# A change to a kernel

A Trainium2 kernel in raw Bass. Each change is traced through the code before it is run; then its result is given, and at the end why.

## The inputs

From the reference program:

~~~python
D_MODEL = 1024
BATCH = 1
SEQ = 512
DEPTH = 2
ROPE_THETA = 500000.0
NORM_EPS = 1e-6
Q_BLOCK = 128
NEG_INF = -1e30
MLA_HEADS = 8
MLA_Q_RANK = 256
MLA_KV_RANK = 128
MLA_NOPE_DIM = 64
MLA_ROPE_DIM = 32
MLA_V_DIM = 64
MLA_QK_DIM = MLA_NOPE_DIM + MLA_ROPE_DIM
NSA_HEADS = 8
NSA_KV_HEADS = 2
NSA_GROUP = NSA_HEADS // NSA_KV_HEADS
NSA_HEAD_DIM = 64
NSA_ROT_DIM = NSA_HEAD_DIM // 4
NSA_BRANCHES = 3
CMP_LEN = 32
CMP_STRIDE = 16
CMP_HIDDEN = 128
SLC_LEN = 64
SLC_TOPK = 16
WINDOW = 512
FORCE_SCORE = 1e6
D_MIX = MLA_HEADS * MLA_V_DIM + NSA_HEADS * NSA_HEAD_DIM
D_FF = 2816
CONV_WIDTH = 3
IN_SPLITS = (MLA_Q_RANK, MLA_KV_RANK, MLA_ROPE_DIM, NSA_HEADS * NSA_HEAD_DIM,
             NSA_BRANCHES * 2 * NSA_KV_HEADS * NSA_HEAD_DIM, NSA_HEADS * NSA_BRANCHES)
IN_COLS = sum(IN_SPLITS)
SPLIT_POINTS = tuple(int(v) for v in np.cumsum(IN_SPLITS)[:-1])
kernel_name = 'hybrid_mla_nsa_convffn'
_drawn_inputs = setup_inputs
def setup_inputs(seed: int = 0) -> dict:
    key = jax.random.key(seed)
    ks = jax.random.split(key, 20)
    def nrm(k, shape, scale):
        return jax.random.normal(k, shape, jnp.float32) * scale
    return {
        'x': nrm(ks[0], (BATCH, SEQ, D_MODEL), 1.0),
        'attn_norm': 1.0 + nrm(ks[1], (DEPTH, D_MODEL), 0.02),
        'w_in': nrm(ks[2], (DEPTH, D_MODEL, IN_COLS), D_MODEL ** -0.5),
        'mla_q_norm': 1.0 + nrm(ks[3], (DEPTH, MLA_Q_RANK), 0.02),
        'mla_kv_norm': 1.0 + nrm(ks[4], (DEPTH, MLA_KV_RANK), 0.02),
        'mla_w_uq': nrm(ks[5], (DEPTH, MLA_Q_RANK, MLA_HEADS * MLA_QK_DIM), MLA_Q_RANK ** -0.5),
        'mla_w_ukv': nrm(ks[6], (DEPTH, MLA_KV_RANK, MLA_HEADS * (MLA_NOPE_DIM + MLA_V_DIM)), MLA_KV_RANK ** -0.5),
        'nsa_gate_bias': nrm(ks[7], (DEPTH, NSA_HEADS * NSA_BRANCHES), 0.02),
        'nsa_cmp_pos': nrm(ks[8], (DEPTH, 2, CMP_LEN, NSA_HEAD_DIM), 0.1),
        'nsa_cmp_w1': nrm(ks[9], (DEPTH, 2, CMP_LEN * NSA_HEAD_DIM, CMP_HIDDEN), (CMP_LEN * NSA_HEAD_DIM) ** -0.5),
        'nsa_cmp_b1': nrm(ks[10], (DEPTH, 2, CMP_HIDDEN), 0.02),
        'nsa_cmp_w2': nrm(ks[11], (DEPTH, 2, CMP_HIDDEN, NSA_HEAD_DIM), CMP_HIDDEN ** -0.5),
        'w_out': nrm(ks[12], (DEPTH, D_MIX, D_MODEL), D_MIX ** -0.5),
        'ffn_norm': 1.0 + nrm(ks[13], (DEPTH, D_MODEL), 0.02),
        'ffn_w_up': nrm(ks[14], (DEPTH, D_MODEL, 2 * D_FF), D_MODEL ** -0.5),
        'ffn_conv_w': nrm(ks[15], (DEPTH, CONV_WIDTH, 2 * D_FF), CONV_WIDTH ** -0.5),
        'ffn_conv_b': nrm(ks[16], (DEPTH, 2 * D_FF), 0.02),
        'ffn_w_down': nrm(ks[17], (DEPTH, D_FF, D_MODEL), D_FF ** -0.5),
        'final_norm': 1.0 + nrm(ks[18], (D_MODEL,), 0.02),
    }
def setup_inputs(seed=0):
    import zlib
    import numpy as np
    out = dict(_drawn_inputs(seed))
    spreads = {}
    factors = {'attn_norm': 6.397,
     'mla_q_norm': 8.0,
     'mla_kv_norm': 8.0,
     'nsa_gate_bias': 8.0,
     'nsa_cmp_b1': 8.0,
     'ffn_conv_b': 2.718,
     'final_norm': 8.37,
     'ffn_norm': 3.126}
    for name, (base, spread) in spreads.items():
        noise = np.random.default_rng([zlib.crc32(name.encode()), seed]).standard_normal(out[name].shape)
        drawn = base * np.exp(spread * noise) if base else spread * noise
        out[name] = __import__('jax').numpy.asarray(drawn.astype(out[name].dtype))
    for name, factor in factors.items():
        out[name] = (out[name] * factor).astype(out[name].dtype)
    return out
~~~

## The kernel

This version passes the check below. Parts that the changes do not touch are left out, as marked.

~~~python
from contextlib import ExitStack
import numpy as np
import concourse.bass as bass
from concourse import mybir
F32 = mybir.dt.float32
F32R = mybir.dt.float32r
BF16 = mybir.dt.bfloat16
ALU = mybir.AluOpType
ACT = mybir.ActivationFunctionType
AX = mybir.AxisListType.X
P = 128
D = 1024
S = 512
L = 2
T = S // P
KD = D // P
# ... lines 17 to 19 left out
H = 8
QR, KVR, ROPE, NOPE, VD = 256, 128, 32, 64, 64
QK = NOPE + ROPE
# ... lines 23 to 25 left out
BR = 3
# ... lines 27 to 30 left out
DFF = 2816
FT = DFF // P
# ... lines 33 to 41 left out
LAT = 3
KP_LAST = (1, 2, 3, 0)
CMP_COLS = 2 * NCP
U_MLA = (H // 2) * T
# ... lines 46 to 55 stand in the diff
C_END = C_B1 + 2
SLOTS = 4
POS_WIN = 2
POS_UKV = POS_WIN + CH * KD // 2
POS_UQ = POS_UKV + 1
POS_CMP = POS_UQ + 2
POS_WOUT = -(-(POS_CMP + 4) // SLOTS) * SLOTS
POS_UP = POS_WOUT + KD
POS_DOWN = POS_UP + 2 * FT
POS_END = POS_DOWN + FT
PERIOD = -(-POS_END // SLOTS) * SLOTS
DOWN_TURNS = FT // SLOTS - 2
assert POS_WOUT % SLOTS == 0 and POS_UP % SLOTS == 0 and POS_DOWN % SLOTS == 0
RAW_POS = [p for p in range(POS_WIN, POS_END) if not POS_CMP + 4 <= p < POS_WOUT]
SPLIT_POS = [p for p in RAW_POS if not POS_CMP <= p < POS_CMP + 4]
MLA_POS = [POS_UKV, POS_UQ, POS_UQ + 1]
# ... lines 72 to 81 stand in the diff
    "x_done": 2 * T, "sd_done": 2 * T, "hn_done": 2 * T, "tp_done": 4 * T, "hh_done": 4 * T,
    "hl_done": 4 * T,
    "hi_done": len(SPLIT_POS), "lo_done": len(SPLIT_POS), "split_used": len(USED_POS), "cmp_used": 4,
    "win_acc": CH * (T - 1), "pj_act": CH * T // 2, "pj_dve": CH * T // 2,
# ... lines 86 to 92 stand in the diff
    "pos_ready": 1, "kcz_ready": 1, "hid_out": 1, "hid_tp": 1, "hid_in": 1, "gelu_in": 1, "gelu_exp": 1, "hid_ready": 1, "kvc_acc": 1, "kch_done": 1,
    "kvc_ready": 1, "cs_acc": G, "cs_out": G, "cs_back": 2, "cs_in": 2, "cs_max": 1, "cs_factor": 1,
    "cs_sub": 1, "cs_exp": 1, "pc_done": 1, "pc_tp": G, "pct_ready": G,
    "t0_done": 2 * FT, "conv_done": FT, "silu_done": FT, "g_done": FT,
    "gh_done": FT, "gl_done": FT, "out_acc": 2 * (T - 1),
}
CREDIT = {"out_acc": T - 1, "hn_done": 1, "lo_done": SLOTS, "split_used": SLOTS}
def at(s, l, n):
    return l * PER_LAYER[s.name] + (n + CREDIT.get(s.name, 0))
# ... lines 102 to 105 left out
    earlier = [p for p in same if p < pos]
# ... lines 107 to 109 left out
    earlier = [p for p in same if p < pos]
# ... lines 111 to 115 left out
def shape_constants():
# ... lines 117 to 121 left out
    table = np.concatenate([np.ones((NOPE, S)), np.concatenate([c, c], 1).T, np.concatenate([-s, s], 1).T], 0)
    table = table * QK ** -0.5
# ... lines 124 to 132 left out
class Steps:
    def __init__(self, per_layer):
        self.per_layer, self.base, self.n = per_layer, 0, 0
# ... lines 136 to 139 left out
    def next(self):
        self.n += 1
        return self.base + self.n
# ... lines 143 to 148 left out
def hybrid_layers(nc, a, out):
    with ExitStack() as ctx:
        def sb(name, shape, dt=F32, scope=ctx):
            return scope.enter_context(nc.sbuf_tensor(name, shape, dt))
# ... lines 153 to 159 left out
        ht_hi = sb("ht_hi", [P, KD, S], F32R)
        ht_lo = sb("ht_lo", [P, KD, S], F32R)
# ... lines 162 to 164 left out
        probs = sb("probs", [P, 3, 2, S])
# ... lines 166 to 168 left out
        table = sb("table", [P, S])
# ... lines 170 to 181 left out
        lat_sd = sb("lat_sd", [P, 2 * T])
        lat_rstd = sb("lat_rstd", [P, 2 * T])
# ... lines 184 to 190 stand in the diff
        hid_b = sb("hid_b", [P, 2])
        v_cmp = sb("v_cmp", [P, G, HD])
        cstat = sb("cstat", [P, 3, T, H])
        tmp_pool = sb("tmp_pool", [P, 2, H, ROT])
        kpe_t = sb("kpe_t", [P, 2, T, ROPE])
# ... lines 196 to 201 left out
        qm = sb("qm", [P, 8, S], F32, attn)
        km = sb("km", [P, 8, S], F32, attn)
        vm = sb("vm", [P, T, H * VD], F32, attn)
# ... lines 205 to 230 left out
        ps = ctx.enter_context(nc.psum_tensor("ps", [P, 8, S], F32))
        def sem(name):
            return ctx.enter_context(nc.semaphore(name))
# ... lines 234 to 240 left out
        lo_done = sem("lo_done")
        split_used = sem("split_used")
        cmp_used = sem("cmp_used")
        win_acc = sem("win_acc")
        pj_act = sem("pj_act")
# ... lines 246 to 251 left out
        lat_hi = sem("lat_hi")
# ... lines 253 to 258 left out
        gates_ready = sem("gates_ready")
        v_acc = sem("v_acc")
# ... lines 261 to 266 stand in the diff
        exp_done = sem("exp_done")
        p_done = sem("p_done")
# ... lines 269 to 274 left out
        it_act = sem("it_act")
        k_twice = sem("k_twice")
        it_dve = sem("it_dve")
        pos_ready = sem("pos_ready")
        kcz_ready = sem("kcz_ready")
        hid_out = sem("hid_out")
        hid_tp = sem("hid_tp")
        hid_in = sem("hid_in")
# ... lines 283 to 287 left out
        kvc_ready = sem("kvc_ready")
# ... lines 289 to 306 left out
        pj = [pj_act, pj_dve]
# ... lines 308 to 317 left out
        dve_chain = ctx.enter_context(nc.semaphore("dve_chain"))
# ... lines 319 to 330 left out
        def _(sp):
# ... lines 332 to 334 left out
            def load(l, pos, src, shape, turn=0):
# ... lines 336 to 338 left out
                else:
                    sp.wait_ge(lo_done, at(lo_done, l, back * len(SPLIT_POS) + nth(SPLIT_POS, prev) + turn))
# ... lines 341 to 385 left out
        def split(l, pos, turn=0):
            return at(lo_done, l, nth(SPLIT_POS, pos) + turn)
        def used(l, pos, turn=0):
# ... lines 389 to 403 left out
        def split_hi(act, l, pos, turn=0, turns=0):
            act.wait_ge(raw_loaded[(pos) % SLOTS], landed(l, pos, turns))
            back, prev = split_before_in_slot(pos)
            if prev in MLA_POS:
                act.wait_ge(qk_acc, at(qk_acc, l, 3 * H // 2))
            else:
                act.wait_ge(split_used, at(split_used, l, back * len(USED_POS) + nth(USED_POS, prev) + turn))
            for d, r, (d0, d1), (r0, r1) in pieces_map(pos):
                last = nc.scalar.activation(d(w_hi)[:, :, d0:d1], r(raw)[:, :, r0:r1], ACT.Copy)
            last.then_inc(hi_done, 1)
        def split_lo(dve, l, pos, turn=0):
            dve.wait_ge(hi_done, at(hi_done, l, nth(SPLIT_POS, pos) + turn))
            for d, r, (d0, d1), (r0, r1) in pieces_map(pos):
                last = nc.vector.tensor_tensor(d(w_lo)[:, :, d0:d1], r(raw)[:, :, r0:r1],
                                               d(w_hi)[:, :, d0:d1].bitcast(F32), ALU.subtract)
            last.then_inc(lo_done, 1)
# ... lines 420 to 422 left out
        def unit(u):
            i, n = ORDER[u % T], u // T
            if u < U_MLA:
                return i, n, 0
            n -= U_MLA // T
            return i, H // 2 + n // 2, n % 2
# ... lines 429 to 441 left out
        def _(pool):
            ch = Steps(2 * (T + T * BR) + 3)
            tt = nc.gpsimd.tensor_tensor
# ... lines 445 to 454 left out
            for l in range(L):
# ... lines 456 to 525 left out
                tt(sc3, sc3, wide(1), ALU.mult).then_inc(pc_done, 1)
                pool.wait_ge(pc_done, at(pc_done, l, 1))
                twice(1)
                pool.wait_ge(t_done, at(t_done, l, U))
# ... lines 530 to 536 left out
        def _(act):
            act.dma_start(ident[:, :], a["c_ident"]).then_inc(ident_loaded, 16)
            act.dma_start(causal[:, S - P:S], a["c_causal"]).then_inc(const_loaded, 16)
            for tile, name in consts[1:]:
                act.dma_start(tile[tuple(slice(None) for _ in tile.shape)], a[name]).then_inc(const_loaded, 16)
            ch = Steps(2 * T + 1)
            activate = nc.scalar.activation
            def norm_stats(l, w, t):
# ... lines 545 to 547 left out
                act.wait_ge(act_chain, ch.next())
                activate(sd[:, t:t + 1], ms[:, t:t + 1], ACT.Sqrt, bias=eps[:, :]).then_inc(sd_done, 1)
# ... lines 550 to 556 left out
            for l in range(L):
# ... lines 558 to 588 left out
                act.wait_ge(act_chain, ch.next())
                activate(lat_sd[:, :], lat_ms[:, :], ACT.Sqrt, bias=eps[:, :]).then_inc(lat_sq, 1)
# ... lines 591 to 593 left out
                split_hi(act, l, POS_UKV)
                evac_chunk(2)
                split_hi(act, l, POS_UQ)
                for n in range(3):
# ... lines 598 to 618 stand in the diff
                    for s in range(2):
                        row = probs[:, u % 3, s, 0:n]
                        last = activate(row, row, ACT.Exp, scale=-1.0,
                                        bias=nmax[:, u % 4, s:s + 1], accum_out=rsum[:, u % 4, s:s + 1])
                    last.then_inc(exp_done, 1)
                def evac_pt(u):
                    n = (unit(u)[0] + 1) * P
                    act.wait_ge(t_done, at(t_done, l, u + 1))
                    if u >= 4:
                        act.wait_ge(pv_done, at(pv_done, l, u // 2 - 1))
                    b, q = n // P, (n // P - 1) % 2 * P
                    activate(pt_half(u)[:, :, 0:b, q:q + P], ps[:, 4:6, 0:n].rearrange("p a (b q) -> p a b q", q=P),
                             ACT.Copy).then_inc(pt_done, 1)
                def evac_out(pair, bank):
                    act.wait_ge(pv_done, at(pv_done, l, pair_done(pair)))
                    activate(ht_hi[:, pair, :], ps[:, bank, :], ACT.Copy).then_inc(oh_done, 1)
                def item_hi(n):
                    kind, i = ITEMS[n]
                    act.wait_ge(it_tp, at(it_tp, l, n + 1))
                    for e in range(2):
                        own = halves(e)[0]
                        if kind == "k":
                            ins = activate(ks[own, 2 * (2 * i + e), :], ps[own, 7, :], ACT.Copy)
                        elif kind == "q":
                            ins = activate(qs[own, 2 * i + e, :], ps[own, 7, :], ACT.Copy, scale=HD ** -0.5)
                        else:
                            tok = ps[own, 7, :].rearrange("p (c m two) -> p two m c", two=2, m=MT // 2)
                            for part in range(2):
                                ins = activate(kst[i][0:HD, part * MT // 2:(part + 1) * MT // 2, e * NC:(e + 1) * NC],
# ... lines 648 to 658 stand in the diff
                        act.wait_ge(gate_in, at(gate_in, l, 1))
                        activate(gates[:, :, :], gate_e[:, :, :], ACT.Exp, scale=-1.0).then_inc(gate_exp, 1)
                    if LAG <= s < U_MLA + LAG and (s - LAG) % T == T - 1:
                        evac_out((s - LAG) // T, 6)
# ... lines 663 to 670 stand in the diff
                        act.wait_ge(cmp_used, at(cmp_used, l, 4))
                        activate(hid_rows, ps[:, 7, 0:CHID], ACT.Copy).then_inc(hid_out, 1)
                    if s == HIDT_STEP + 1:
                        act.wait_ge(gelu_in, at(gelu_in, l, 1))
                        activate(gelu_t, gelu_t, ACT.Exp, scale=-2.0 * (2.0 / np.pi) ** 0.5).then_inc(gelu_exp, 1)
                    if s == KVC_STEP:
# ... lines 677 to 680 left out
                    if s in CS_STEP:
                        g = CS_STEP.index(s)
                        act.wait_ge(cs_acc, at(cs_acc, l, g + 1))
                        activate(cs_t[g], ps[:, 7, :], ACT.Copy).then_inc(cs_out, 1)
                    if s == CS_MAX_STEP + 1:
                        act.wait_ge(cs_sub, at(cs_sub, l, 1))
                        activate(scp, scp, ACT.Exp).then_inc(cs_exp, 1)
                    if s in PC_STEP:
# ... lines 689 to 697 stand in the diff
                norm_hi(l, 1, 0)
                norm_stats(l, 1, 2)
                norm_hi(l, 1, 1)
                split_hi(act, l, POS_UP)
                norm_stats(l, 1, 3)
                norm_hi(l, 1, 2)
                split_hi(act, l, POS_UP + 1)
# ... lines 705 to 707 left out
                def up_tail(f, fl, pos_turn):
# ... lines 709 to 715 left out
                    activate(silu[:, fl, :], conv[:, fl, 0, :], ACT.Silu).then_inc(silu_done, 1)
# ... lines 717 to 722 left out
                def g_split_hi(k, n, turn=0):
                    act.wait_ge(g_done, at(g_done, l, min(n + 1, FT) + turn))
                    if n >= 2:
                        act.wait_ge(split_used, used(l, POS_DOWN + n - 2, turn))
# ... lines 727 to 746 left out
            for t in range(T):
                act.wait_ge(x_done, at(x_done, L, t + 1))
                ins = activate(ps[:, 2 * t:2 * t + 2, :], x[:, t, :].rearrange("p (a n) -> p a n", a=2), ACT.Square,
                               scale=D ** -0.5, accum_out=ms[:, t:t + 1])
                ins.then_inc(act_chain, 1)
                act.wait_ge(act_chain, L * ch.per_layer + t + 1)
                activate(sd[:, t:t + 1], ms[:, t:t + 1], ACT.Sqrt, bias=eps[:, :]).then_inc(sd_done, 1)
        @block.vector
        def _(dve):
# ... lines 756 to 762 stand in the diff
            v.memset(eps[:, :], EPS).then_inc(const_ready, 1)
            v.memset(ps[:, :, :], 0.0).then_inc(const_ready, 1)
            v.memset(causal[:, 0:S - P], 0.0).then_inc(const_ready, 1)
            def norm_rows(l, w, t, final=False):
                dve.wait_ge(sd_done, at(sd_done, l, w * T + t + 1))
                v.reciprocal(rstd[:, t:t + 1], sd[:, t:t + 1]).then_inc(dve_chain, 1)
                dve.wait_ge(dve_chain, ch.next())
# ... lines 770 to 776 left out
                stt(out=hn[:, t % 2, :], in0=x[:, t, :], scalar=rstd[:, t:t + 1], in1=norm_g[:, :], op0=ALU.mult,
                    op1=ALU.mult).then_inc(hn_done, 1)
# ... lines 779 to 784 left out
            def add_x(l, w, t):
# ... lines 786 to 792 left out
                tt(xt, xt, ps[:, 2 * t:2 * t + 2, :], ALU.add).then_inc(x_done, 1)
            for l in range(L):
# ... lines 795 to 811 left out
                def evac_chunk(c):
                    for t in range(1, T, 2):
                        if t < T - 1:
                            dve.wait_ge(win_acc, at(win_acc, l, c * (T - 1) + t + 1))
                        else:
                            dve.wait_ge(split_used, used(l, POS_WIN + (c + 1) * KD // 2 - 1))
# ... lines 818 to 832 left out
                tt(kpe_t[:, 1, :, :].rearrange("p t (a b) -> p t a b", a=2),
                           kp.rearrange("p t (a b) -> p t a b", a=2)[:, :, ::-1, :], rs, ALU.mult).then_inc(dve_chain, 1)
                dve.wait_ge(dve_chain, ch.next())
                twice = lambda n: kpe_t[:, n, :, :].unsqueeze(2).broadcast_to([P, T, 2, ROPE])
                tt(kpe_r[:, :, :, :], twice(0), twice(1), ALU.add).then_inc(kpe_ready, 1)
                dve.wait_ge(lat_sq, at(lat_sq, l, 1))
                v.reciprocal(lat_rstd[:, :], lat_sd[:, :]).then_inc(dve_chain, 1)
                dve.wait_ge(dve_chain, ch.next())
# ... lines 841 to 854 left out
                split_lo(dve, l, POS_UQ)
                for n in range(3):
                    dve.wait_ge(lat_hi, at(lat_hi, l, n + 1))
                    tt(ht_lo[:, LAT + n, :], ps[:, n, :], ht_hi[:, LAT + n, :].bitcast(F32), ALU.subtract)\
                        .then_inc(lat_lo, 1)
                split_lo(dve, l, POS_UQ + 1)
# ... lines 861 to 869 stand in the diff
                    if u >= 3:
                        dve.wait_ge(t_done, at(t_done, l, u - 2))
                    sc = score_banks(u)
                    for s in range(2):
                        last = v.tensor_tensor_reduce(probs[:, u % 3, s, 0:n], sc[:, s, :], causal[:, S - n:S], -1.0, -NEG,
                                                      ALU.add, ALU.min, nmax[:, u % 4, s:s + 1])
                    last.then_inc(max_done, 1)
                def scale_probs(u):
                    n = (unit(u)[0] + 1) * P
# ... lines 879 to 895 stand in the diff
                    tt(ht_lo[:, pair, :], ps[:, bank, :], ht_hi[:, pair, :].bitcast(F32), ALU.subtract)\
                        .then_inc(ol_done, 1)
                def item_lo(n):
                    kind, i = ITEMS[n]
                    dve.wait_ge(it_act, at(it_act, l, n + 1))
# ... lines 901 to 913 left out
                    ins.then_inc(it_dve, 1)
# ... lines 915 to 922 left out
                def cs_scale():
                    dve.wait_ge(cs_exp, at(cs_exp, l, 1))
                    v.tensor_reduce(st(1), sc3, AX, ALU.add).then_inc(dve_chain, 1)
                    dve.wait_ge(dve_chain, ch.next())
                    v.reciprocal(st(2), st(1)).then_inc(dve_chain, 1)
                    dve.wait_ge(dve_chain, ch.next())
                    tt(cstat[:, 0, :, :], cstat[:, 2, :, :], gates[:, :, 0:H * BR:BR], ALU.mult).then_inc(dve_chain, 1)
                    dve.wait_ge(dve_chain, ch.next())
                    tt(cstat[:, 1, :, :], cstat[:, 0, :, :],
                       rowok[:, :].unsqueeze(2).broadcast_to([P, T, H]), ALU.mult).then_inc(cs_factor, 1)
# ... lines 933 to 938 stand in the diff
                        dve.wait_ge(hid_tp, at(hid_tp, l, 1))
                        pos = ps[:, 7, 0:2 * CMP_COLS].rearrange("p (a c) -> p a c", a=2)[:, :, 2 * NC]
                        tt(hid_b[:, :], pos, cols[:, C_B1:C_B1 + 2], ALU.add).then_inc(dve_chain, 1)
                        dve.wait_ge(dve_chain, ch.next())
# ... lines 943 to 947 left out
                        last.then_inc(hid_in, 1)
                    if s == HIDT_STEP + 2:
                        dve.wait_ge(gelu_exp, at(gelu_exp, l, 1))
                        v.tensor_scalar(gelu_t, gelu_t, 1.0, None, ALU.add).then_inc(dve_chain, 1)
                        dve.wait_ge(dve_chain, ch.next())
                        v.reciprocal(gelu_t, gelu_t).then_inc(dve_chain, 1)
                        dve.wait_ge(dve_chain, ch.next())
                        tt(hid_flat, hid_flat, gelu_t, ALU.mult).then_inc(hid_ready, 1)
                    if s == KVC_STEP + 1:
                        dve.wait_ge(kch_done, at(kch_done, l, 1))
                        tt(kc_lo[:, :, :], ps[:, 7, S - G * NCP:S].rearrange("p (g c) -> p g c", g=G),
                           kc_hi[:, :, :].bitcast(F32), ALU.subtract)
                        v.tensor_copy(v_cmp[:, :, :], ps[:, 7, 0:G * HD].rearrange("p (g c) -> p g c", g=G))\
# ... lines 961 to 970 stand in the diff
                        cs_scale()
                    if s == 3:
                        dve.wait_ge(gate_exp, at(gate_exp, l, 1))
                        v.tensor_scalar(gates[:, :, :], gates[:, :, :], 1.0, None, ALU.add).then_inc(dve_chain, 1)
                        dve.wait_ge(dve_chain, ch.next())
                        v.reciprocal(gates[:, :, :], gates[:, :, :]).then_inc(gates_ready, 1)
                    if LAG <= s < U_MLA + LAG and (s - LAG) % T == T - 1:
                        out_lo((s - LAG) // T, 6)
# ... lines 979 to 987 stand in the diff
                add_x(l, 1, 1)
                norm_rows(l, 1, 1)
# ... lines 990 to 993 left out
                split_lo(dve, l, POS_UP)
# ... lines 995 to 1001 left out
                def up_tail(f, fl, turn):
                    for tap in (1, 0):
                        for uv in range(2):
                            if tap == 1:
                                dve.wait_ge(t0_done, at(t0_done, l, turn + 2 * fl + uv + 1))
# ... lines 1007 to 1010 left out
                        if tap == 1:
                            ins.then_inc(dve_chain, 1)
                            dve.wait_ge(dve_chain, ch.next())
                    ins.then_inc(conv_done, 1)
                    dve.wait_ge(silu_done, at(silu_done, l, turn // 2 + fl + 1))
                    dve.wait_ge(conv_done, at(conv_done, l, turn // 2 + fl + 1))
                    tt(g_all[:, bass.ds(f, 1), :], silu[:, fl, :].unsqueeze(1), conv[:, fl, 1, :].unsqueeze(1),
                       ALU.mult).then_inc(g_done, 1)
# ... lines 1019 to 1025 left out
                def g_split_lo(k, n, turn=0):
                    dve.wait_ge(gh_done, at(gh_done, l, n + 1 + turn))
# ... lines 1028 to 1052 left out
        def _(pe):
            mm = nc.tensor.matmul
            def mm3(o, lhs, rhs, start, stop):
                mm(o, lhs[0], rhs[0], start=start, stop=False)
                mm(o, lhs[0], rhs[1], start=False, stop=False)
                return mm(o, lhs[1], rhs[0], start=False, stop=stop)
# ... lines 1059 to 1069 left out
            for l in range(L):
# ... lines 1071 to 1091 left out
                def win_piece(c, n):
                    pos = POS_WIN + c * KD // 2 + n
                    kp = KP_LAST[n] if c == CH - 1 else n
                    pe.wait_ge(lo_done, split(l, pos))
                    w = [wslot(b, pos, [2, CW]) for b in (w_hi, w_lo)]
                    for kk in range(2):
                        k = 2 * kp + kk
                        first, final = n + kk == 0, n == KD // 2 - 1 and kk == 1
                        for t in range(T):
                            if first and c >= 2:
                                pe.wait_ge(pj[t % 2], at(pj[t % 2], l, (c - 2) * T // 2 + t // 2 + 1))
# ... lines 1103 to 1128 left out
                for n in range(3):
                    pe.wait_ge(pj[n % 2], at(pj[n % 2], l, 2 * T // 2 + n // 2 + 1))
# ... lines 1131 to 1142 left out
                ukv = [b[:, POS_UKV % SLOTS, :] for b in (w_hi, w_lo)]
                uq = [[b[:, (POS_UQ + k) % SLOTS, :].rearrange("p (h c) -> p h c", h=H) for b in (w_hi, w_lo)]
                      for k in range(2)]
                lat = lambda n, c: [ht_hi[:, LAT + n, c], ht_lo[:, LAT + n, c]]
                every = slice(0, S)
                def queries(h, bank):
                    for k in range(2):
                        last = mm3(ps[:, bank, :], [uq[k][0][:, h, :], uq[k][1][:, h, :]], lat(1 + k, every), k == 0, k == 1)
                    last.then_inc(qk_acc, 1)
                def keys(pair, bank):
                    c = slice(2 * pair * NOPE, 2 * (pair + 1) * NOPE)
                    mm3(ps[:, bank, :], [w[:, c] for w in ukv], lat(0, every), True, True).then_inc(qk_acc, 1)
# ... lines 1155 to 1168 stand in the diff
                    qt = slice(i * P, (i + 1) * P)
                    if u >= 2:
                        pe.wait_ge(max_done, at(max_done, l, u - 1))
# ... lines 1172 to 1178 stand in the diff
                            c = 4 * (h // GROUP) + 2 * branch
                            one_bank = 2 * n <= S
# ... lines 1181 to 1184 left out
                def turn(u):
                    i = unit(u)[0]
                    pe.wait_ge(p_done, at(p_done, l, u + 1))
                    if u >= 1:
                        pe.wait_ge(pt_done, at(pt_done, l, u))
                    for s in range(2):
                        for b in range(i + 1):
                            last = nc.tensor.transpose(ps[:, 4 + s, b * P:(b + 1) * P],
                                                       probs[:, u % 3, s, b * P:(b + 1) * P], ident[:, :])
                    last.then_inc(t_done, 1)
                def values(u):
                    _, pair, branch = unit(u)
                    n, q0 = half_blocks(u), (half_blocks(u) - 2) * P
                    pe.wait_ge(pt_done, at(pt_done, l, u + 1))
                    r = pair - H // 2
                    bank = 6 if r < 0 else 6 + r % 2
                    first = u % T == 1 and branch == 0
                    if first and pair > 0:
                        if r >= 2:
                            pe.wait_ge(ol_done, at(ol_done, l, pair - 1))
                        elif r == 1:
                            pe.wait_ge(pct_ready, at(pct_ready, l, G))
                        else:
                            pe.wait_ge(ol_done, at(ol_done, l, pair))
                    closing = r >= 0 and branch == 1 and u % T == T - 1
                    def compressed(hh):
                        m, g = NCP * (hh % GROUP), hh // GROUP
                        return mm(ps[64 * (hh % 2):64 * (hh % 2) + HD, bank, :], v_cmp[m:m + NCP, g, :],
                                  pct[m:m + NCP, g, :], start=False, stop=True)
                    for b in range(n):
                        q = P if b == n - 1 else 0
                        for s in range(2):
                            if r < 0:
                                v = vm[:, b, (2 * pair + s) * VD:(2 * pair + s + 1) * VD]
                            else:
                                c = COL_KV + (branch + 1) * 2 * G * HD + G * HD + r // 2 * HD
                                v = proj[:, b, c:c + HD]
                            last = mm(ps[64 * s:64 * s + VD, bank, q0 + q:q0 + 2 * P], v, pt_half(u)[:, s, b, q:2 * P],
                                      start=b == 0 and (first or r < 0),
                                      stop=b == n - 1 and r < 0)
                    if closing:
                        if r == 0:
                            pe.wait_ge(pct_ready, at(pct_ready, l, G))
                            settle(pe)
                        for hh in (2 * r, 2 * r + 1):
                            last = compressed(hh)
                    last.then_inc(pv_done, 1)
                def item(n):
                    kind, i = ITEMS[n]
                    if n >= 1:
                        pe.wait_ge(it_act, at(it_act, l, n))
                        pe.wait_ge(it_dve, at(it_dve, l, n))
# ... lines 1237 to 1260 left out
                def project_out(t, slot_w, lhs, start, stop):
                    tk = slice(t * P, (t + 1) * P)
                    for hf in range(2):
                        last = mm3(ps[:, 2 * t + hf, :], [lhs[0][:, tk], lhs[1][:, tk]],
                                   [b[:, slot_w, hf * HALF:(hf + 1) * HALF] for b in (w_hi, w_lo)], start, stop)
                    return last
                def scores_back(b):
                    for t in range(2 * b, 2 * b + 2):
                        for g in range(G):
                            c = (t % 2) * G * P + g * P
# ... lines 1271 to 1332 stand in the diff
                            pe.wait_ge(cs_out, at(cs_out, l, CS_STEP.index(s - 1) + 1))
                        item(n)
                    if s == HID_STEP:
                        pe.wait_ge(it_act, at(it_act, l, 2))
                        pe.wait_ge(it_dve, at(it_dve, l, 2))
# ... lines 1338 to 1340 left out
                    if s == HIDT_STEP:
                        pe.wait_ge(hid_out, at(hid_out, l, 1))
# ... lines 1343 to 1348 stand in the diff
                           hid[:, 0, :, :].rearrange("p g c -> p (g c)"), start=True, stop=True)
                        for g in range(G):
# ... lines 1351 to 1354 left out
                    if s in CS_STEP:
                        g = CS_STEP.index(s)
                        n = sum(t < s for t in ITEM_STEP)
                        pe.wait_ge(it_dve, at(it_dve, l, n))
                        pe.wait_ge(kvc_ready, at(kvc_ready, l, 1))
# ... lines 1360 to 1372 left out
                    if s in PC_STEP:
                        g = PC_STEP.index(s)
                        if g == 0:
                            pe.wait_ge(it_dve, at(it_dve, l, NI))
# ... lines 1377 to 1380 left out
                            last = nc.tensor.transpose(ps[:, 7, t * P:(t + 1) * P],
                                                       scp[:, t, g * GROUP:(g + 1) * GROUP, :], ident[:, :])
# ... lines 1383 to 1389 stand in the diff
                    last.then_inc(split_used, 1)
                for t in range(T):
                    for k in range(KD - SLOTS, KD):
                        if t == 0:
                            pe.wait_ge(lo_done, split(l, POS_WOUT + k))
                        last = project_out(t, k % SLOTS, [ht_hi[:, k, :], ht_lo[:, k, :]], False, k == KD - 1)
# ... lines 1396 to 1408 left out
                pe.wait_ge(lo_done, split(l, POS_UP))
# ... lines 1410 to 1412 left out
                pe.wait_ge(lo_done, split(l, POS_UP + 1))
# ... lines 1414 to 1416 left out
                up_half(POS_UP, 0, 0, slice(two, S)).then_inc(split_used, 1)
                up_half(POS_UP + 1, 1, 0, slice(three, S)).then_inc(split_used, 1)
                for uv in range(2):
                    pe.wait_ge(lo_done, split(l, POS_UP + 2 + uv))
                    up_half(POS_UP + 2 + uv, 4 + uv, 0).then_inc(split_used, 1)
                with pe.Fori(0, FT // 2 - 1) as j:
                    for e in range(2):
                        pe.wait_ge(g_done, at(g_done, l, e + 1 + 2 * j))
                        for uv in range(2):
                            pos = POS_UP + SLOTS + 2 * e + uv
                            pe.wait_ge(lo_done, split(l, pos, SLOTS * j))
                            up_half(pos, 4 * e + uv, SLOTS * j).then_inc(split_used, 1)
                g_pair = [[g_hi[:, slot, :], g_lo[:, slot, :]] for slot in range(2)]
                def down_ready(n, turn=0):
                    pe.wait_ge(lo_done, split(l, POS_DOWN + n, turn))
                    pe.wait_ge(gl_done, at(gl_done, l, n + 1 + turn))
                down_ready(0)
                for t in (1, 3, 0, 2):
                    if t == 0:
                        pe.wait_ge(g_done, at(g_done, l, FT - 1))
                    if t == 2:
                        pe.wait_ge(g_done, at(g_done, l, FT))
# ... lines 1439 to 1478 left out
~~~

## The check

Each version is built for the chip and then run in the instruction-level simulator with its race detector on. The run must end, and the outputs must be finite and agree with the reference within bounds. A version can fail by a data race, a semaphore race, a deadlock, NaN or inf, wrong values, a read of memory that it has not written, or a refusal by the build. The simulator fills memory that was never written with NaN and refuses most reads of bytes that still belong to an earlier tile. The race detector takes semaphore waits and drains, with what follows from them, as order. Queue order serves between TensorE's matmuls and transposes, except in the row-tile case below; on another engine it does not order a compute instruction's write after an earlier compute instruction's read, whatever the distance. It also counts as data races, when nothing orders them, two engines on one PSUM bank and 32-partition quadrant, reads included; two matmuls from different row tiles of one tiling mode into one bank and quadrant; and two Pool instructions in which different Q7 cores both read or both write the same 16 partitions, the cores being counted from each operand's start partition. A wait on an engine's compute instruction covers its earlier compute instructions. Most reads of SBUF or PSUM bytes last written under another tensor's name are refused, padding included.

## Change 1, to the kernel above

~~~diff
--- before.py
+++ after.py
@@ -46,10 +46,8 @@
 U_NSA = (H // 2) * 2 * T
 U = U_MLA + U_NSA
 LAG = 4
+T_LAG = 3
 ORDER = (2, 3, 0, 1)
-PT_FIRST_MLA = (0, 2)
-VALUES_FIRST = (4, 6)
-PT_FIRST_NSA = (0, 1, 2)
 C_TAP, C_CB = 0, TAPS * 2 * FT
 C_POS = C_CB + 2 * FT
 C_B1 = C_POS + 2 * MT
@@ -72,10 +70,13 @@
 USED_POS = [p for p in SPLIT_POS if p not in MLA_POS]
 CMP_POS = list(range(POS_CMP, POS_CMP + 4))
 LOADS_PER_SLOT = [sum(p % SLOTS == s for p in RAW_POS) for s in range(SLOTS)]
-ITEMS = [("c", 0), ("c", 1), ("k", 0), ("q", 0), ("q", 1), ("q", 2), ("q", 3), ("k", 1)]
+ITEMS = [("c", 0), ("c", 1), ("q", 0), ("k", 0), ("q", 1), ("q", 2), ("q", 3), ("k", 1)]
 NI = len(ITEMS)
-QK_STEPS = U_MLA - T
-ITEM_STEP = [3, 5, 12, 13, 14, 16, 17, 23]
+FIRST_PROJ = [("q", 0, 0), ("k", 0, 1), ("q", 1, 2), ("q", 2, 3), ("k", 1, 4), ("q", 3, 5), ("v", 0, 6), ("v", 1, 7)]
+STEP_PROJ = [[("v", 2, 4), ("v", 3, 5)], [("q", 4, 6), ("k", 2, 7), ("q", 5, 4)], [("q", 6, 5), ("k", 3, 6), ("q", 7, 7)]]
+FILL = 3
+WOUT_STEP = [U_MLA + 4 * T, U_MLA + 5 * T, U_MLA + 6 * T, U_MLA + 7 * T]
+ITEM_STEP = [3, 5, 10, 12, 14, 16, 17, 23]
 HID_STEP, HIDT_STEP, KVC_STEP = 7, 8, 11
 CS_STEP, BACK_STEP, CS_MAX_STEP, CS_SCALE_STEP, PC_STEP = [15, 18], [19, 20], 21, 23, [25, 26]
 PER_LAYER = {
@@ -86,7 +87,7 @@
     "lat_sq": 1, "lat_ready": 1, "kpe_ready": 1, "lat_tp": 4, "cols_tp": 1, "lat_hi": 4,
     "lat_lo": 3, "cols_ready": 1,
     "q_roped": 1, "k_roped": 1, "gate_in": 1, "gate_exp": 1, "gates_ready": 1,
-    "v_acc": T, "v_ready": T, "qk_acc": 3 * H // 2, "q_ready": H, "k_ready": H // 2,
+    "v_acc": T, "v_ready": T, "qk_acc": 3 * H // 2, "q_ready": H, "k_ready": H // 2, "kpe_done": 1,
     "sc_done": U, "max_done": U, "exp_done": U, "p_done": U, "t_done": U, "pt_done": U, "pv_done": U // 2,
     "oh_done": H, "ol_done": H,
     "k_twice": G, "it_tp": NI, "it_act": NI, "it_dve": NI,
@@ -184,7 +185,6 @@
         nmax = sb("nmax", [P, 4, 2])
         rsum = sb("rsum", [P, 4, 2])
         rinv = sb("rinv", [P, 4, 2])
-        rgate = sb("rgate", [P, 4, 2])
         gate_e = sb("gate_e", [P, T, H * BR])
         gates = sb("gates", [P, T, H * BR])
         hid = sb("hid", [P, 2, G, NCP])
@@ -261,6 +261,7 @@
         v_ready = sem("v_ready")
         qk_acc = sem("qk_acc")
         k_ready = sem("k_ready")
+        kpe_done = sem("kpe_done")
         q_ready = sem("q_ready")
         sc_done = sem("sc_done")
         max_done = sem("max_done")
@@ -598,21 +599,26 @@
                     act.wait_ge(lat_tp, at(lat_tp, l, n + 1))
                     activate(ht_hi[:, LAT + n, :], ps[:, n, :], ACT.Copy).then_inc(lat_hi, 1)
                 act.wait_ge(lat_tp, at(lat_tp, l, 4))
-                for n in range(4):
-                    last = activate(km[NOPE:P, 2 * n, :], ps[0:2 * ROPE, 3, :], ACT.Copy)
+                for n in range(2):
+                    last = activate(km[NOPE:P, n, :], ps[0:2 * ROPE, 3, :], ACT.Copy)
                 last.then_inc(lat_hi, 1)
                 split_hi(act, l, POS_UQ + 1)
                 evac_chunk(3)
                 def k_rows(pair, bank):
                     act.wait_ge(qk_acc, at(qk_acc, l, 3 * pair + 2))
                     for e in range(2):
-                        last = activate(km[0:NOPE, 4 * (pair % 2) + 2 * e, :], ps[e * NOPE:(e + 1) * NOPE, bank, :], ACT.Copy)
+                        last = activate(km[0:NOPE, 2 * pair + e, :], ps[e * NOPE:(e + 1) * NOPE, bank, :], ACT.Copy)
                     last.then_inc(k_ready, 1)
-                k_rows(0, 1)
-                for n in range(T):
-                    t = T - 1 - n
+                def v_rows(n, bank):
                     act.wait_ge(v_acc, at(v_acc, l, n + 1))
-                    activate(vm[:, t, :], ps[:, 4 + t, :], ACT.Copy).then_inc(v_ready, 1)
+                    activate(vm[:, n, :], ps[:, bank, :], ACT.Copy).then_inc(v_ready, 1)
+                def evac_proj(kind, n, bank):
+                    if kind == "k":
+                        k_rows(n, bank)
+                    if kind == "v":
+                        v_rows(n, bank)
+                for job in FIRST_PROJ:
+                    evac_proj(*job)
                 def exps(u):
                     n = (unit(u)[0] + 1) * P
                     act.wait_ge(max_done, at(max_done, l, u + 1))
@@ -648,11 +654,11 @@
                                                tok[:, 0, :, part:part + NC], ACT.Copy)
                     ins.then_inc(it_act, 1)
                 for s in range(U + LAG):
-                    early = s % T in (PT_FIRST_MLA if s < U_MLA else PT_FIRST_NSA)
-                    if early and 0 <= s - 2 < U:
-                        evac_pt(s - 2)
-                    if s < QK_STEPS and s % T == 1:
-                        k_rows(s // T + 1, 7)
+                    if s < len(STEP_PROJ):
+                        for job in STEP_PROJ[s]:
+                            evac_proj(*job)
+                    if 0 <= s - T_LAG < U:
+                        evac_pt(s - T_LAG)
                     if s < U:
                         exps(s)
                     if s == 2:
@@ -663,8 +669,6 @@
                     if s - LAG >= U_MLA and (s - LAG - U_MLA) % (2 * T) == 2 * T - 1:
                         pair = (s - LAG - U_MLA) // (2 * T)
                         evac_out(H // 2 + pair, 6 + pair % 2)
-                    if not early and 0 <= s - 2 < U:
-                        evac_pt(s - 2)
                     if s in ITEM_STEP:
                         item_hi(ITEM_STEP.index(s))
                     if s == HID_STEP:
@@ -689,9 +693,9 @@
                         g = PC_STEP.index(s)
                         act.wait_ge(pc_tp, at(pc_tp, l, g + 1))
                         activate(pct[:, g, :], ps[:, 7, :], ACT.Copy).then_inc(pct_ready, 1)
-                    if s == U_MLA + 4 * T:
-                        split_hi(act, l, POS_WOUT)
-                for k in range(1, KD):
+                    if s in WOUT_STEP:
+                        split_hi(act, l, POS_WOUT + WOUT_STEP.index(s))
+                for k in range(len(WOUT_STEP), KD):
                     split_hi(act, l, POS_WOUT + k)
                 norm_stats(l, 1, 0)
                 norm_stats(l, 1, 1)
@@ -756,7 +760,7 @@
             ch = Steps(0)
             v = nc.vector
             tt, stt = v.tensor_tensor, v.scalar_tensor_tensor
-            ch.per_layer = 2 * T + 3 + U_MLA + 2 * U_NSA + 6 + FT
+            ch.per_layer = 2 * T + 3 + U + 6 + FT
             dve.sem_inc(lo_done, CREDIT["lo_done"])
             dve.sem_inc(hn_done, CREDIT["hn_done"])
             v.memset(hid[:, :, :, :], 0.0).then_inc(const_ready, 1)
@@ -861,9 +865,16 @@
                 evac_chunk(3)
                 def q_rows(n, bank):
                     dve.wait_ge(qk_acc, at(qk_acc, l, 3 * (n // 2) + (1, 3)[n % 2]))
-                    tt(qm[:, 2 * (n % 4), :], ps[:, bank, :], table[:, :], ALU.mult).then_inc(q_ready, 1)
-                q_rows(0, 0)
-                q_rows(1, 2)
+                    tt(qm[:, n, :], ps[:, bank, :], table[:, :], ALU.mult).then_inc(q_ready, 1)
+                def evac_proj(kind, n, bank):
+                    if kind == "q":
+                        q_rows(n, bank)
+                for job in FIRST_PROJ:
+                    evac_proj(*job)
+                dve.wait_ge(lat_hi, at(lat_hi, l, 4))
+                for n in range(2, H):
+                    last = v.tensor_copy(km[NOPE:P, n, :], km[NOPE:P, 0, :])
+                last.then_inc(kpe_done, 1)
                 def row_max(u):
                     n = (unit(u)[0] + 1) * P
                     dve.wait_ge(sc_done, at(sc_done, l, u + 1))
@@ -879,17 +890,15 @@
                     dve.wait_ge(exp_done, at(exp_done, l, u + 1))
                     v.reciprocal(rinv[:, u % 4, :], rsum[:, u % 4, :]).then_inc(dve_chain, 1)
                     dve.wait_ge(dve_chain, ch.next())
-                    r = rinv
-                    if u >= U_MLA:
-                        i, pair, branch = unit(u)
-                        c = BR * 2 * (pair - H // 2) + 1 + branch
-                        tt(rgate[:, u % 4, :], rinv[:, u % 4, :], gates[:, i, c:c + BR + 1:BR],
-                           ALU.mult).then_inc(dve_chain, 1)
-                        dve.wait_ge(dve_chain, ch.next())
-                        r = rgate
+                    r = rinv[:, u % 4, :]
                     for s in range(2):
-                        last = v.tensor_scalar(probs[:, u % 3, s, 0:n], probs[:, u % 3, s, 0:n],
-                                               r[:, u % 4, s:s + 1], None, ALU.mult)
+                        row = probs[:, u % 3, s, 0:n]
+                        if u < U_MLA:
+                            last = v.tensor_scalar(row, row, r[:, s:s + 1], None, ALU.mult)
+                        else:
+                            i, pair, branch = unit(u)
+                            c = BR * (2 * (pair - H // 2) + s) + 1 + branch
+                            last = v.tensor_scalar(row, row, r[:, s:s + 1], gates[:, i, c:c + 1], ALU.mult, ALU.mult)
                     last.then_inc(p_done, 1)
                 def out_lo(pair, bank):
                     dve.wait_ge(oh_done, at(oh_done, l, pair + 1))
@@ -933,6 +942,11 @@
                 for s in range(U + LAG):
                     if s < U:
                         row_max(s)
+                    if s < len(STEP_PROJ):
+                        for job in STEP_PROJ[s]:
+                            evac_proj(*job)
+                    if 0 <= s - 1 < U:
+                        scale_probs(s - 1)
                     if s - 1 in ITEM_STEP:
                         item_lo(ITEM_STEP.index(s - 1))
                     if s == HIDT_STEP + 1:
@@ -961,10 +975,6 @@
                             .then_inc(kvc_ready, 1)
                     if s - 1 in BACK_STEP:
                         cs_mask(BACK_STEP.index(s - 1))
-                    if s < QK_STEPS and s % 2 == 0:
-                        q_rows(s // 2 + 2, 7)
-                    if 0 <= s - 1 < U:
-                        scale_probs(s - 1)
                     if s == CS_MAX_STEP:
                         cs_less_max()
                     if s == CS_SCALE_STEP:
@@ -979,9 +989,9 @@
                     if s - LAG >= U_MLA and (s - LAG - U_MLA) % (2 * T) == 2 * T - 1:
                         pair = (s - LAG - U_MLA) // (2 * T)
                         out_lo(H // 2 + pair, 6 + pair % 2)
-                    if s == U_MLA + 4 * T + 1:
-                        split_lo(dve, l, POS_WOUT)
-                for k in range(1, KD):
+                    if s - 1 in WOUT_STEP:
+                        split_lo(dve, l, POS_WOUT + WOUT_STEP.index(s - 1))
+                for k in range(len(WOUT_STEP), KD):
                     split_lo(dve, l, POS_WOUT + k)
                 add_x(l, 1, 0)
                 norm_rows(l, 1, 0)
@@ -1155,14 +1165,14 @@
                 pe.wait_ge(lo_done, split(l, POS_UQ + 1))
                 pe.wait_ge(lat_lo, at(lat_lo, l, 3))
                 pe.wait_ge(lat_hi, at(lat_hi, l, 4))
-                queries(0, 0)
-                keys(0, 1)
-                queries(1, 2)
-                for n in range(T):
-                    t = T - 1 - n
+                def latent_values(t, bank):
                     pe.wait_ge(pj[t % 2], at(pj[t % 2], l, 3 * T // 2 + t // 2 + 1))
-                    mm3(ps[:, 4 + t, :], lat(0, slice(t * P, (t + 1) * P)), [w[:, H * NOPE:] for w in ukv], True,
+                    mm3(ps[:, bank, :], lat(0, slice(t * P, (t + 1) * P)), [w[:, H * NOPE:] for w in ukv], True,
                         True).then_inc(v_acc, 1)
+                def project(kind, n, bank):
+                    {"q": queries, "k": keys, "v": latent_values}[kind](n, bank)
+                for job in FIRST_PROJ:
+                    project(*job)
                 def scores(u):
                     i, pair, branch = unit(u)
                     n = (i + 1) * P
@@ -1172,7 +1182,7 @@
                     sc = score_banks(u)
                     for s in range(2):
                         if u < U_MLA:
-                            c = 4 * (pair % 2) + 2 * s
+                            c = 2 * pair + s
                             last = mm(sc[:, s, :], qm[:, c, qt], km[:, c, 0:n], start=True, stop=True)
                         else:
                             h = 2 * (pair - H // 2) + s
@@ -1271,62 +1281,56 @@
                             last = nc.tensor.transpose(ps[:, 7, c:c + P], cs_t[g][:, t * P:(t + 1) * P], ident[:, :])
                     last.then_inc(cs_back, 1)
                 for s in range(U + LAG):
+                    if 0 <= s - T_LAG < U:
+                        if s == T_LAG:
+                            pe.wait_ge(q_ready, at(q_ready, l, H - 1))
+                        turn(s - T_LAG)
                     if s < U_MLA and s % T == 0:
                         pe.wait_ge(q_ready, at(q_ready, l, 2 * (s // T) + 2))
                         pe.wait_ge(k_ready, at(k_ready, l, s // T + 1))
+                    if s == T:
+                        pe.wait_ge(kpe_done, at(kpe_done, l, 1))
                     if s == U_MLA:
+                        pe.wait_ge(it_dve, at(it_dve, l, 4))
+                        pe.wait_ge(k_twice, at(k_twice, l, 1))
+                    if s == U_MLA + 2 * T:
                         pe.wait_ge(it_dve, at(it_dve, l, 5))
-                        pe.wait_ge(k_twice, at(k_twice, l, 1))
                     if s == U_MLA + GROUP * T:
                         pe.wait_ge(k_twice, at(k_twice, l, 2))
                     if s < U:
                         scores(s)
+                    if s == 0:
+                        pe.wait_ge(k_ready, at(k_ready, l, 2))
+                        pe.wait_ge(q_ready, at(q_ready, l, 4))
                     if s == 1:
+                        pe.wait_ge(v_ready, at(v_ready, l, 3))
+                    if s == 2:
                         pe.wait_ge(v_ready, at(v_ready, l, T))
-                    if s in (U + 1, U + 2):
+                        pe.wait_ge(q_ready, at(q_ready, l, 5))
+                        pe.wait_ge(k_ready, at(k_ready, l, 3))
+                    if s < len(STEP_PROJ):
+                        for job in STEP_PROJ[s]:
+                            project(*job)
+                    if s == LAG + 1:
+                        pe.wait_ge(k_ready, at(k_ready, l, H // 2))
+                    if s >= LAG and s % 2 == 1:
+                        values(s - LAG)
+                    if s >= U and s - U < FILL:
                         pe.wait_ge(max_done, at(max_done, l, U))
-                        pe.wait_ge(lo_done, split(l, POS_WOUT))
-                        project_out(s - U - 1, 0, [ht_hi[:, 0, :], ht_lo[:, 0, :]], True, False)
-                    if s >= LAG and s in VALUES_FIRST and s % 2 == 1:
-                        values(s - LAG)
-                    if s < QK_STEPS and s % T < 3:
-                        pair = s // T + 1
-                        if s == 0:
-                            pe.wait_ge(v_ready, at(v_ready, l, 1))
-                        elif s % T == 0:
-                            pe.wait_ge(q_ready, at(q_ready, l, 2 * pair))
-                        elif s % T == 1:
-                            pe.wait_ge(q_ready, at(q_ready, l, 2 * pair + 1))
-                        else:
-                            pe.wait_ge(k_ready, at(k_ready, l, pair + 1))
-                        if s - 1 in ITEM_STEP:
-                            pe.wait_ge(it_dve, at(it_dve, l, ITEM_STEP.index(s - 1) + 1))
-                        if s - 1 == HID_STEP:
-                            pe.wait_ge(hid_out, at(hid_out, l, 1))
-                        if s - 1 == HIDT_STEP:
-                            pe.wait_ge(hid_in, at(hid_in, l, 1))
-                        if s - 1 == KVC_STEP:
-                            pe.wait_ge(kvc_ready, at(kvc_ready, l, 1))
-                        if s % T == 1:
-                            keys(pair, 7)
-                        else:
-                            queries(2 * pair + (s % T) // 2, 7)
-                    if s >= LAG and s not in VALUES_FIRST and s % 2 == 1:
-                        values(s - LAG)
-                    if 0 <= s - 2 < U:
-                        turn(s - 2)
-                    if T <= s <= QK_STEPS:
-                        if s < QK_STEPS and s % T == 1:
-                            pe.wait_ge(k_ready, at(k_ready, l, s // T + 2))
-                        else:
-                            pe.wait_ge(q_ready, at(q_ready, l, min(s // 2 + 3, H)))
+                        pe.wait_ge(lo_done, split(l, POS_WOUT + s - U))
+                        for t in range(2):
+                            project_out(t, s - U, [ht_hi[:, s - U, :], ht_lo[:, s - U, :]], s == U, False)
+                    if s == T_LAG:
+                        pe.wait_ge(q_ready, at(q_ready, l, H))
                     if s == ITEM_STEP[0]:
                         pe.wait_ge(q_roped, at(q_roped, l, 1))
                         pe.wait_ge(k_roped, at(k_roped, l, 1))
                     if s in ITEM_STEP:
                         n = ITEM_STEP.index(s)
-                        if n == 2:
+                        if ITEMS[n] == ("k", 0):
                             pe.wait_ge(kvc_ready, at(kvc_ready, l, 1))
+                        if ITEMS[n] == ("q", 0):
+                            pe.wait_ge(hid_in, at(hid_in, l, 1))
                         if n == NI - 1:
                             pe.wait_ge(cs_in, at(cs_in, l, 2))
                         if s - 1 in CS_STEP:
@@ -1343,6 +1347,8 @@
                         settle(pe)
                         nc.tensor.transpose(ps[:, 7, 0:P], hid_rows, ident[:, :]).then_inc(hid_tp, 1)
                     if s == KVC_STEP:
+                        pe.wait_ge(it_act, at(it_act, l, 3))
+                        pe.wait_ge(it_dve, at(it_dve, l, 3))
                         pe.wait_ge(hid_ready, at(hid_ready, l, 1))
                         settle(pe)
                         mm(ps[:, 7, S - G * NCP:S], cmp_w2[:, 0:2, :].rearrange("p a b -> p (a b)"),
@@ -1383,7 +1389,7 @@
                         last.then_inc(pc_tp, 1)
                 for k in range(KD - SLOTS):
                     pe.wait_ge(lo_done, split(l, POS_WOUT + k))
-                    for t in range(2 if k == 0 else 0, T):
+                    for t in range(2 if k < FILL else 0, T):
                         if k == 0 and t == T - 1:
                             pe.wait_ge(ol_done, at(ol_done, l, H))
                         last = project_out(t, k % SLOTS, [ht_hi[:, k, :], ht_lo[:, k, :]], k == 0, False)
~~~

### Trace

1. Hunks in order.
- Constants: `T_LAG = 3` added; `PT_FIRST_*`, `VALUES_FIRST` and `QK_STEPS` removed. `ITEMS` and `ITEM_STEP` are reordered. `FIRST_PROJ`, `STEP_PROJ`, `FILL` and `WOUT_STEP` are new.
- `PER_LAYER`: `kpe_done` added. Tile `rgate` removed, semaphore `kpe_done` added.
- ACT: the rope rows of `km` are written for n 0 and 1 only. `k_rows` targets `2 * pair + e`; `v_rows` and `evac_proj` take a bank. `evac_pt(s - 3)` moves to the top of the step. WOUT splits go to steps 32, 36, 40, 44.
- DVE: the chain count changes. `q_rows` writes `qm[:, n, :]`. Six `tensor_copy` into `km`. `scale_probs` uses two pointer scalars and moves up.
- PE: `FIRST_PROJ` fills banks 0 to 7, `STEP_PROJ` banks 4 to 7. `turn` lag is 3, there are new waits, and the fill projection covers k 0 to 2 for t 0 and 1.

2. Projection indices. PE order is q0,k0,q1,q2,k1,q3,(v0,v1,v2,v3),q4,k2,q5,q6,k3,q7. `qk_acc` reaches 1,2,3,4,5,6 over the first six. `q_rows` waits 3*(n//2)+(1,3): q0 1, q1 3, q2 4, q3 6, q4 7, q7 12. `k_rows` waits 3*pair+2: 2, 5, 8, 11. All match. `v_acc` n+1 with v0..v3 in order also matches.

3. Loop banks. Step 0 puts v2 in 4 and v3 in 5, after `k_ready` 2 (k1 left 4) and `q_ready` 4 (q3 left 5). Step 1 puts q4 in 6, k2 in 7, q5 in 4 after `v_ready` 3, which covers v0, v1 and v2. Step 2 puts q6 in 5, k3 in 6, q7 in 7 after `v_ready` 4, `q_ready` 5 (q4) and `k_ready` 3 (k2). Step 3 begins with `q_ready` H-1 = 7, so q5 and q6 have left 4 and 5 before `turn(0)`. `q_ready` 8 frees bank 7 before item 0, and `k_ready` 4 at step 5 frees bank 6 before `values(1)`. The loop holds together.

4. Does the first round hold equally? What occupied banks 4 to 7 before `FIRST_PROJ`? The window projection takes chunks in two halves: at first use with c >= 2 a bank waits for chunk c-2's evacuation, `at(pj[t % 2], l, (c - 2) * T // 2 + t // 2 + 1)`. The latent transposes sit at `ps[:, n, :]` for n 0..2 and wait for `2 * T // 2 + n // 2 + 1`, chunk 2's rows, so chunk 2 was in 0..3. The removed code wrote `ps[:, 4 + t, :]` behind `3 * T // 2 + t // 2 + 1`, chunk 3's row t. Hence chunk 3's row t occupies bank 4 + t: 4 and 6 are read out by ACT (`pj_act` 7 and 8), 5 and 7 by DVE (`pj_dve` 7 and 8), numbers for layer 0.

5. The waits in front of the new writers. PE waits `lo_done` for POS_UQ+1, `lat_lo` 3, `lat_hi` 4. Then `project("q",0,0)`, `("k",0,1)`, `("q",1,2)`, `("q",2,3)` run; bank 3's rope rows were read before `lat_hi` 4. Next is `project("k",1,4)`. `keys` is one `mm3` with no wait; `start=True` overwrites bank 4.
Is ACT's chunk 3 read of bank 4 before it? ACT's order is the rope copies with `.then_inc(lat_hi, 1)`, then `split_hi(act, l, POS_UQ + 1)`, then `evac_chunk(3)`. Both signals PE has consumed precede `evac_chunk(3)`. DVE likewise runs `split_lo(dve, l, POS_UQ + 1)`, which feeds `lo_done`, before its own `evac_chunk(3)`. A wait on an engine's compute instruction covers its earlier compute instructions, not its later ones. Nothing printed orders the bank 4 evacuation before `keys(1, 4)`.

6. The following jobs. `queries(3, 5)` has no `pj` wait, yet DVE reads row 1 from bank 5. `latent_values(0, 6)` waits with t = 0 for `pj_act` 7, while bank 6 holds row 2, released at 8. `latent_values(1, 7)` waits for `pj_dve` 7, while bank 7 holds row 3, released at 8. The formula still follows t although the bank no longer does. That makes four unordered pairs: a write onto unread projection values, and an access by two engines to one bank and quadrant. The Trainium skill's PSUM page says that such overlap is not arbitrated but raises a collision and spoils data.

7. Could left-out lines close it? PE lines 1131 to 1142 stand before these writes. ACT's chunk 3 read follows the fourth `lat_hi`, so a closing wait would have to come after the last latent transpose. The old explicit wait in the v loop suggests that there is none. Those lines cannot be read, which leaves a small doubt.

8. `km` rope rows. ACT writes n 0 and 1, `lat_hi` 4 orders DVE's `tensor_copy` from n 0 into n 2..7, and `kpe_done` is waited for at s == T, before pair 1 uses n 2 and 3. Pair 0 uses n 0 and 1. Closed by `pe.wait_ge(kpe_done, at(kpe_done, l, 1))`.

9. `scale_probs`. Two pointer scalars, `rinv` and `gates`, are both fp32, as the Trainium skill's page on DVE scalar operands asks for a shared dtype. The reciprocal that increments `gates_ready` comes at DVE step 3, before u 16, and the `dve_chain` wait in `scale_probs`, on a later DVE compute instruction, covers it. Chain steps: one per unit gives U, and one removed per NSA unit turns U_MLA + 2*U_NSA into U; consistent.

10. Slots and deadlock. `row_max(3)` waits `t_done` 1; PE's `turn(0)` at step 3 needs `p_done` 1 from DVE's step 1, so it proceeds. `evac_pt(4)` at ACT step 7 needs `pv_done` 1, from `values(1)` at PE step 5, which needs `pt_done` 2 from ACT step 4. No cycle. The last trips run `turn(47)` at step 50 and `values(47)` at 51.

11. Items. q0 is now item 2 at step 10 behind `hid_in`; KVC at 11 waits for `it_act` and `it_dve` 3; k0 at 12 waits for `kvc_ready`. The first NSA unit waits for `it_dve` 4, covering c, c, q0, k0; q1 (item 4, step 14) is waited for as 5 at step 24. Closed.

12. WOUT. Slots 0..3 are split at ACT steps 32, 36, 40, 44 and DVE one later. PE fills at 48, 49, 50 with k 0, 1, 2 for t 0 and 1, starting at k 0; the later loop takes t 2 and 3 for k < 3. Each sum is added once, and `max_done` U frees the score banks.

13. Weighing. Later parts trace clean. The first fault met is `keys(1, 4)` writing bank 4 with no order against ACT's `evac_chunk(3)`, followed by banks 5, 6 and 7. The detector needs only the missing order, so wrong values would come behind it. The forecast is a data race, subject only to the unseen PE lines.

Verdict before the run: it fails with a data race (chance of passing: 7 in 100).

### Result

The version failed with a data race.

~~~text
PsumBankConflict: PSUM bank conflict (core 0): PE WRITE(ps) and the earlier Activation READ(ps) both use PSUM bank 4, partitions 0-31, and nothing orders them: the earlier instruction is Activation instruction #67 and engine PE is only synchronized with Activation instructions through #66.
Prior Instruction I-817 : ACT Activation wait:S[win_acc]>=10 out=[dt.float32@proj_set+1290:[[6880, 128], [1, 430]]] in=[dt.float32@ps_set+2048:[[4096, 128], [1, 430]], 0, 1, 0] func=ActivationFunctionType.Copy  update:S[pj_act]++1
Current Instruction I-4875 :  PE Matmult out=[dt.float32@ps_set+2048:[[4096, 128], [1, 512]]] in=[dt.float32r@ht_hi_set+1536:[[4096, 128], [1, 512]], dt.float32r@w_hi_set+2176:[[4096, 128], [1, 128]]] start_tensor_calc=True stop_tensor_calc=False tile_size=(128, 128) tile_position=(0, 0) 
~~~

## Trying a fix

Steps 5 and 6 found this fault. I-817, `win_acc` >= 10, is chunk 3 row 0's read of bank 4; I-4875 is `keys(1, 4)`, synchronized only through #66. Each first use of banks 4 to 7 must wait by bank, including `queries(3, 5)` and both `latent_values` jobs.

~~~diff
--- before.py
+++ after.py
@@ -1167,5 +1167,4 @@
                 pe.wait_ge(lat_hi, at(lat_hi, l, 4))
                 def latent_values(t, bank):
-                    pe.wait_ge(pj[t % 2], at(pj[t % 2], l, 3 * T // 2 + t // 2 + 1))
                     mm3(ps[:, bank, :], lat(0, slice(t * P, (t + 1) * P)), [w[:, H * NOPE:] for w in ukv], True,
                         True).then_inc(v_acc, 1)
@@ -1173,4 +1172,7 @@
                     {"q": queries, "k": keys, "v": latent_values}[kind](n, bank)
                 for job in FIRST_PROJ:
+                    row = job[2] - T
+                    if row >= 0:
+                        pe.wait_ge(pj[row % 2], at(pj[row % 2], l, 3 * T // 2 + row // 2 + 1))
                     project(*job)
                 def scores(u):
~~~

Banks 4, 5, 6 and 7 now wait for `pj_act` 7, `pj_dve` 7, `pj_act` 8 and `pj_dve` 8 in layer 0, with the layer offset added by `at`. Both engines run `evac_chunk(3)` before their `FIRST_PROJ` evacuations, so no cycle appears. Later uses are ordered by `k_ready`, `q_ready` and `v_ready`. The remaining risk is a second fault in the reordered items, or a left-out line that depends on the old `qm` and `km` layout. Chance of passing: 77 in 100.

The patched version passed the check.

The pass confirms that, with the waits taken by bank, no race or second fault shows in the simulator; the patched version was not run on a chip. The patch cures the fault and gives up no part of the change. "must wait by bank" is too strong: one pair of waits for both counts at 8 before `keys(1, 4)` would also order all four, more coarsely. Removing the wait from `latent_values` was not tested alone, and the printed lines show no other first use of banks 4 to 7 that lacks an order.

## Why change 1 failed

The deciding rule is in the Trainium skill's PSUM page and in the check: two engines on one bank and quadrant need an order between them. Before the change the v loop protected these banks: it made the first writes to `ps[:, 4 + t, :]`, each behind the `pj` wait for the same t.

A chip could give wrong results too, if the timing lets the accesses meet or the write come first. The hardware does not arbitrate two engines on one bank and quadrant, and a `start` write can also destroy unread projection values.

The trace in hindsight. The forecast was right, with the right cause. Steps 4 and 5 decided it and hold.

Step 7 rested on left-out PE lines and on an inference from the old wait. The message settles that doubt for bank 4. The further conflicts of step 6 on banks 5, 6 and 7 were not run alone, but the patched version has a wait for each, so it has none of them. Its pass also supports steps 8 to 12 as far as the simulator goes.

To carry over. When jobs are reassigned to PSUM banks, recompute each wait from the bank's previous occupant rather than from the new job's index, and check that the jobs newly placed there have such a wait, or are already ordered by an earlier one.
